# A change to a kernel

A Trainium2 kernel in raw Bass. Each change is traced through the code before it is run; then its result is given, and at the end why.

## The inputs

From the reference program:

~~~python
D_MODEL = 1024
BATCH = 1
SEQ = 512
DEPTH = 2
DEC_BATCH = 8
DEC_SEQ = 8
PAST_LEN = 256
PAGE_SIZE = 128
N_A = DEPTH // 2
N_B = DEPTH - N_A
CONV_W = 31
N_HEADS = 16
N_KV = 4
GROUP = N_HEADS // N_KV
HEAD_DIM = D_MODEL // N_HEADS
KV_W = N_KV * HEAD_DIM
Q_W = N_HEADS * HEAD_DIM
L_CMP = 32
STRIDE = 16
CMP_R = L_CMP // STRIDE
CMP_HID = 2 * HEAD_DIM
L_SEL = 64
TOP_N = 16
WINDOW = 512
Q_BLK = 128
D_FF = (8 * D_MODEL + 3 * 256 - 1) // (3 * 256) * 256
N_MOD = 6 * DEPTH + 4
EPS = 1e-6
FORCE = 1e3
NEG = -1e30
kernel_name = 'yoco_conformer_nsa_decoder_step'
~~~

The reference program's inputs, by name, type and shape:

~~~text
x_prompt: float32 [1, 512, 1024]
x_sample: float32 [8, 8, 1024]
cache_kv: float32 [20, 128, 4, 4, 64]
page_table: int32 [8, 2]
state_win: float32 [8, 256, 2, 4, 64]
state_conv: float32 [1, 8, 30, 1024]
c_prompt: float32 [1, 1024]
c_sample: float32 [8, 1024]
w_ada: float32 [1024, 16384]
b_ada: float32 [16384]
norm_g: float32 [2, 2, 1024]
conv_w_pw1: float32 [1, 1024, 2048]
conv_b_pw1: float32 [1, 2048]
conv_w_dw: float32 [1, 31, 1024]
conv_b_dw: float32 [1, 1024]
conv_ln_g: float32 [1, 1024]
conv_ln_b: float32 [1, 1024]
conv_w_pw2: float32 [1, 1024, 1024]
ffn_w_up: float32 [2, 1024, 5632]
ffn_w_down: float32 [2, 2816, 1024]
kv_norm_g: float32 [1024]
w_kv: float32 [1024, 1536]
w_cmp1: float32 [2, 32, 64, 128]
w_cmp2: float32 [2, 128, 64]
pe_cmp: float32 [2, 32, 64]
nsa_w_in: float32 [1, 1024, 1072]
nsa_w_o: float32 [1, 1024, 1024]
final_norm_g: float32 [1024]
~~~

## The kernel

This version passes the check below. Parts that the changes do not touch are left out, as marked.

~~~python
from contextlib import ExitStack
import concourse.bass as bass
from concourse import mybir
F32 = mybir.dt.float32
F32R = mybir.dt.float32r
I32 = mybir.dt.int32
ACT = mybir.ActivationFunctionType
ALU = mybir.AluOpType
AX = mybir.AxisListType
P = 128
D = 1024
DC = D // P
# ... lines 13 to 19 left out
NP = FF // P
# ... lines 21 to 24 left out
NH, NKV, G, HD = 16, 4, 4, 64
# ... lines 26 to 35 left out
SLOPES = [2.0 ** (-8.0 * (h + 1) / NH) for h in range(NH)]
# ... lines 37 to 41 left out
UNITS = []
# ... lines 43 to 55 left out
U_FFN = [len(UNITS), 0]
# ... lines 57 to 60 left out
UNITS += [("in", 0, DC, _m * P, P) for _m in range(DC)] + [("in", 0, DC, D, 3 * NH)]
# ... lines 62 to 70 left out
class Pair:
    def __init__(self, s, layer, c_, i, count, nth):
        self.s, self.layer, self.c, self.i = s, layer, c_, i
        self.first, self.last = i == 0, i == count - 1
        self.p = CH0[c_] + CH[c_] - count + i
        self.n = NP * layer + self.p
        self.before = u_down(layer, c_) - 1
        slot = self.before % RING
        first_buf, first_set = (1 if slot < 2 else 0), (1 if slot < 2 else 0)
        self.buf = (first_buf + i) % 2
        self.nth = nth[self.buf]
        nth[self.buf] += 1
        self.a, self.d, self.b = [(0, 1, 2), (4, 5, 3)][(first_set + i) % 2]
        s2, s1, s0 = [2 * ((self.before - back) % RING) for back in (2, 1, 0)]
        self.blocks = [6, s2, s2 + 1, s1, s1 + 1, s0]
        self.freed_at = [self.before - 2, self.before - 1, self.before - 1, self.before, self.before, self.before + 1]
def _pairs():
    out, nth = [], [0, 0]
    for layer in range(2):
        for c_ in range(len(CH)):
            count = CH[c_] - (PLAIN_PAIRS if c_ == 0 else 0)
            for i in range(count):
                out.append(Pair(len(out), layer, c_, i, count, nth))
    return out
PAIRS = _pairs()
def section(layer, c_):
    return [q for q in PAIRS if (q.layer, q.c) == (layer, c_)]
PART_OF_PRODUCT = [1, 1, 2, 3, 4, 5, 6]
PRODUCT_OF_PART = [2, 3, 4, 5, 6, 7]
STRIP = 512
N_STRIP = 16 * D // STRIP
# ... lines 102 to 121 stand in the diff
SMP_BACK = [3, 8, 8, 10, 12, 12, 14, 15]
def KVI(n):
    return PROMPTS[n]
# ... lines 125 to 130 left out
    for x_ in range(0, steps, 2):
# ... lines 132 to 135 left out
def _attention_plan():
    plan, items = [], []
    def put(m):
        plan.append(m)
        if m[0] == "prod" and m[2] == len(_blocks(m[1])) - 1:
            items.append(m[1])
            plan.append(("out", m[1], 0))
    for j in range(len(PROMPTS) + 1):
# ... lines 144 to 158 left out
        while n_old < len(old) or n_smp < len(smp):
            if n_smp < len(smp) and (n_smp * max(len(old), 1) < n_old * len(smp) * (2 if j == SMP_BACK[-1] else 1) or n_old == len(old)):
                rest.append(smp[n_smp])
                n_smp += 1
            else:
                rest.append(old[n_old])
# ... lines 165 to 168 left out
            put(m)
    return plan, items
# ... lines 171 to 182 stand in the diff
            out += todo.pop(0)
        out.append(m)
    return out + [m for ms in todo for m in ms]
# ... lines 186 to 188 left out
SLOT = {m: k for k, m in enumerate(m for m in ATT if m[0] in ("score", "cmp", "s_score"))}
TURN = {m: k for k, m in enumerate(m for m in ATT if m[0] in TURNS)}
PBUF = {m: k % 4 for k, m in enumerate(m for m in ATT if m[0] == "turn")}
PROD = {m: k for k, m in enumerate(m for m in ATT if m[0] == "prod")}
assert ITEMS == list(range(len(PROMPTS)))
# ... lines 194 to 202 left out
def build(nc, a, o, c):
    ctx = ExitStack()
    with ctx:
        sems = {}
        def S(name):
            if name not in sems:
                sems[name] = ctx.enter_context(nc.semaphore(name))
            return sems[name]
        base = [(nc.sbuf_base + 31) // 32 * 32]
        def at(name, shape, off, dt=F32):
            return nc.alloc_sbuf_tensor_at(name, shape, dt, offset=off)
# ... lines 214 to 254 left out
        rR = region(16896)
        raw = at("raw", [P, RING + 1, DC, P], rR)
        PTs = at("PTs", [P, 7, P], rR)
        Ps = at("Ps", [P, 2, 2, NKS], rR + 5632)
# ... lines 259 to 262 left out
        at_6 = [rW + 3 * DC * P * 4, rW + 16384 + 3 * DC * P * 4, rR + 3 * DC * P * 4,
# ... lines 264 to 273 left out
        rA = region(RING_ADA * 4 * STRIP * 4)
        ada = at("ada", [P, RING_ADA, 4, STRIP], rA)
        rX = rA + RING_ADA * 4 * STRIP * 4 - half_k
        assert 2 * 4 * STRIP * 4 + rA <= rX
        Th = [at(f"Th{i}", [P, 4, HT], tF + i * half_k, F32R) for i in range(3)]
        Tl = [at(f"Tl{i}", [P, 4, HT], off_, F32R) for i, off_ in enumerate((tF + 4 * half_k, tF + 3 * half_k, rX))]
        Tf = [at(f"Tf{i}", [P, 4, HT], off_) for i, off_ in enumerate((tF + 4 * half_k, tF + 3 * half_k, rX))]
# ... lines 281 to 284 left out
        Cb.append(at("C2", [P, 2 * NKV, 2, HD], rR + 3 * DC * P * 4))
# ... lines 286 to 291 left out
        gates = at("gates", [P, 4, NH, 3], o3)
# ... lines 293 to 296 left out
        assert o3 + 1312 <= rA + RING_ADA * 4 * STRIP * 4
# ... lines 298 to 300 left out
        expd = at("expd", [3 * NH, 3, P], rH + 34816)
        PT = [at(f"PT{i}", [P, G * P], off_) for i, off_ in enumerate((o2, o2 + 2048, rH + 34816, rW + 30720))]
# ... lines 303 to 308 left out
        Cs = [at(f"Cs{i}", [P, 2, 512], off_) for i, off_ in enumerate((rW + 10240, rW + 18432, rR + 10752))]
        Cw = [at(f"Cw{i}", [P, 2, 512], off_) for i, off_ in enumerate((rW + 14336, rW + 22528, rT))]
# ... lines 311 to 315 left out
        Z = [at(f"Z{i}", [P, 4, HT], off_) for i, off_ in enumerate((rT, rR2))]
# ... lines 317 to 322 left out
        rG = region(2 * D * 4)
        stage = at("stage", [P, 2, D], rG)
        yrows = at("yrows", [P, 3, D], rF)
# ... lines 326 to 332 stand in the diff
        ident = place("ident", [P, P])
        ones = place("ones", [P, P])
# ... lines 335 to 337 left out
        badaT = at("badaT", [P, P], rB)
        w2t = at("w2t", [P, 2, HD], rB)
        cpad = place("cpad", [P, DC, 32])
# ... lines 341 to 353 left out
        slk = place("slk", [P, NH])
# ... lines 355 to 357 left out
        badaL = place("badaL", [P, 4 * len(LATE)])
        assert base[0] <= nc.sbuf_usable_end, (base[0], nc.sbuf_usable_end)
        ps = ctx.enter_context(nc.psum_tensor("ps", [P, 8, 512], F32))
# ... lines 361 to 382 left out
        tile_done, tile_free = S("tile_done"), S("tile_free")
        ada_in = [S(f"ada_in{i}") for i in range(3)]
# ... lines 385 to 390 stand in the diff
             "down0": a["ffn_w_down"][0], "down1": a["ffn_w_down"][1]}
        wada = a["w_ada"].rearrange("(c p) n -> p c n", p=P)
        def load_unit(sp, u):
            name, r0, K, c0, w = UNITS[u]
            slot = u % RING
            src = W[name][r0:r0 + K * P, :].rearrange("(c p) n -> p c n", p=P)
            sp.dma_start(raw[:, slot, 0:K, 0:w], src[:, :, c0:c0 + w]).then_inc(raw_in[slot], 16)
        def load_pair(sp, q):
# ... lines 399 to 404 stand in the diff
            if n < ADA_LATE:
                eng.wait_ge(ada_in[n % RING_ADA], 16 * (n // RING_ADA + 1))
            else:
                eng.wait_ge(ada_in[ada_at(n)], 16 * (ADA_LATE // RING_ADA + (n - ADA_LATE) // 2 + 1))
        def load_ada(sp, n):
            if n >= RING_ADA:
                sp.wait_ge(ada_used, n - RING_ADA + 1 if n < ADA_LATE + 2 else n - 1)
            c0, k0 = ORDER[n // 2] * STRIP, n % 2 * 4
            landed = ada_in[ada_at(n)]
            sp.dma_start(ada[:, ada_at(n)], wada[:, k0:k0 + 4, c0:c0 + STRIP]).then_inc(landed, 16)
# ... lines 415 to 445 left out
        def _(sp):
            sp.dma_start(ident[:], c["ident"]).then_inc(S("id_in"), 16)
            n_ada = 0
            def strips(n):
                nonlocal n_ada
                while n_ada < min(n, 2 * N_EARLY):
                    load_ada(sp, n_ada)
                    n_ada += 1
            u_next = 0
            def unit():
                nonlocal u_next
                if u_next >= RING:
                    sp.wait_ge(lo_ready, u_next - RING + 1)
                load_unit(sp, u_next)
                u_next += 1
            strips(4)
            unit()
            unit()
            strips(8)
            unit()
            strips(9)
            unit()
            strips(11)
            unit()
            strips(12)
            unit()
            strips(2 * (STRIPS_FIRST + STRIPS_AHEAD) + RING_ADA)
            for u in range(2, U_PW2):
                if u < U_PW2 - 1:
                    unit()
                strips(n_ada + 2 * STRIP_PLAN[u])
            assert n_ada == 2 * S_LN + 1
            assert u_next == U_PW2 + RING
            strips(2 * (S_PW2 + 1))
            def plain(to):
                nonlocal u_next
                while u_next < to:
                    sp.wait_ge(lo_ready, u_next - RING + 1)
                    load_unit(sp, u_next)
                    u_next += 1
            for layer in range(2):
                if layer:
                    plain(U_WO)
                    def sample_rows(b):
                        if b < 2:
                            sp.wait_ge(tile_done, U_WO)
                        elif b == 2:
                            sp.wait_ge(S("gs_dve"), 2)
                            sp.wait_ge(S("pt_pe"), TURN[("p_gates", 0, 0)] + 1)
                        else:
                            sp.wait_ge(S("pt_pe"), TURN[("s_prod", b - 3, 0)] + 1)
                        for pg in range(NPG):
                            page = sp.value_load(pgt[0:1, b * NPG + pg:b * NPG + pg + 1], min_val=0,
                                                 max_val=a["cache_kv"].shape[0] - 1)
                            n = PG // 2
                            sp.dma_start(Cs[b % 3][pg * n:(pg + 1) * n],
                                         page_rows[bass.ds(page, 1), :, :, 512:1024].rearrange("n q e f -> (n q) e f"))\
# ... lines 503 to 524 stand in the diff
                for c_ in range(len(CH)):
                    for q in section(layer, c_):
                        if q.i == 0:
                            sp.wait_ge(lo_ready, q.before)
                        elif q.i == 1:
                            sp.wait_ge(lo_ready, q.before + 1)
                        else:
# ... lines 532 to 537 stand in the diff
                        sp.wait_ge(S("part_lo"), 6 * (gone + 1))
                        sp.wait_ge(S("part_sum"), 4 * (gone + 1))
                        plain(u + 1)
                    plain(u_down(layer, c_) + DC)
            plain(NU)
            for tb in range(5):
                n = P if tb < 4 else TS
                sp.wait_ge(S("fe_act"), tb + 1)
                if tb >= 2:
                    sp.wait_ge(S("fe_dve"), tb - 1)
                dst = o["y_prompt"][0, tb * P:(tb + 1) * P, :] if tb < 4 else o["y_sample"].rearrange("b t d -> (b t) d")
                sp.dma_start(dst, final_rows(tb, n)).then_inc(S(f"y_out{tb % 2}"), 16)
            sp.wait_ge(S("y_out0"), 48)
            sp.wait_ge(S("y_out1"), 32)
        @block.gpsimd
        def _(pool):
# ... lines 554 to 567 left out
            nc.gpsimd.memset(ones[:], 1.0).then_inc(S("const"), 1)
            nc.gpsimd.memset(epst[:], EPS).then_inc(S("const"), 1)
            nc.gpsimd.memset(cpad[:], 0.0).then_inc(S("const"), 1)
            nc.gpsimd.memset(u_p[:, :, 0:CW - 1], 0.0).then_inc(S("const"), 1)
# ... lines 572 to 584 left out
            pool.wait_ge(ada_used, 2 * STRIPS_FIRST - 1)
# ... lines 586 to 614 left out
            nc.gpsimd.memset(up8[96:P, :, TP + 4 * STEPS - 8:], 0.0).then_inc(S("const"), 1)
            pool.wait_ge(S("const"), 5)
# ... lines 617 to 628 left out
            pool.wait_ge(S("const"), 5)
            add_chunk(DC - 4)
            pool.wait_ge(S("cr_ev"), 2)
            pool.dma_start(o["conv_prompt"][0, 0], stage[0:CW - 1, 0, :]).then_inc(S("cr_out"), 16)
            for t in range(NT):
# ... lines 634 to 640 stand in the diff
                pool.dma_start(tmask[:], c["tmask"]).then_inc(S("cb_in"), 16)
# ... lines 642 to 650 stand in the diff
                    pool.wait_ge(S("ct_pe"), b - 2)
                for pg in range(NPG):
                    page = pool.value_load(pgt[0:1, b * NPG + pg:b * NPG + pg + 1], min_val=0,
# ... lines 654 to 659 left out
            def through(n):
                if n == 0:
                    pool.dma_start(o["conv_sample"][0, :, 0:CW - 1 - NT, :],
                                   a["state_conv"][0, :, NT:CW - 1, :]).then_inc(S("thru"), 16)
                else:
# ... lines 665 to 672 stand in the diff
                    pool.wait_ge(S("part_sum"), 4 * (q.s + 1))
                    if c_ >= 2 and n_thru < 1 + NB:
                        through(n_thru)
# ... lines 676 to 682 left out
            pool.wait_ge(S("product"), 7 * len([q for q in PAIRS if q.layer == 0]))
# ... lines 684 to 738 left out
        def _(act):
            A = nc.scalar.activation
            def split_hi(u):
# ... lines 742 to 745 left out
                if u >= RING:
                    act.wait_ge(tile_done, u - RING + 1)
# ... lines 748 to 754 stand in the diff
                    act.wait_ge(tile_done, q.freed_at[k])
                else:
                    act.wait_ge(S("product"), 7 * (q.s - 1) + PRODUCT_OF_PART[k])
                b = q.blocks[k]
                if k == 0:
                    A(bh[:, b:b + 2].rearrange("p b c n -> p (b c) n"), raw[:, 2 * q.buf], ACT.Copy).then_inc(S("part_hi"), 1)
                else:
                    src = raw[:, 2 * q.buf + 1, 4:8] if k == 5 else Sf[:, k - 1]
# ... lines 763 to 774 left out
            def strip_out(s_, turned):
                if s_ is not None:
                    act.wait_ge(ada_used, 2 * s_ + 2)
                    if s_ >= 4:
                        act.wait_ge(ada_tr, s_ - 3)
                    A(row_of(s_), strip_bank(s_), ACT.Copy).then_inc(ada_row, 1)
                if turned is not None:
                    act.wait_ge(ada_tr, turned + 1)
                    for k in range(4):
                        q = 4 * ORDER[turned] + k
                        A(mods[:, q, :], ps[:, 7, 32 * k:32 * k + 9], ACT.Identity, bias=badaT[:, q:q + 1]).then_inc(ada_ev, 1)
# ... lines 786 to 811 left out
            def whole_half(g, h, cc):
                dst = Tf[1][:, cc - 4, 0:TP - HT] if h else Tf[cc // 4 * 2][:, cc % 4, :]
                n = HT if h == 0 else TP - HT
                if h == 0 and cc == 4:
                    act.wait_ge(ada_used, ADA_LATE)
# ... lines 817 to 885 left out
            act.wait_ge(S("const"), 4)
            A(cpad[:, :, 0:1 + NB], ps[:, 6, 0:72].rearrange("p (b k) -> p k b", k=DC), ACT.Copy).then_inc(S("c_act"), 1)
# ... lines 888 to 958 left out
            for j in range(DC):
                for k in range(2):
                    u = 2 * j + k
                    if STRIP_PLAN[u] > 1:
                        strip_out(s_, s_ - 1)
# ... lines 964 to 972 left out
                    if u == 1:
                        split_hi(3)
                        strip_out(s_, None)
# ... lines 976 to 982 left out
                    if STRIP_PLAN[u]:
                        strip_out(s_, s_ - 1)
# ... lines 985 to 991 left out
            act.wait_ge(S("const"), 5)
# ... lines 993 to 1005 left out
            strip_out(s_, s_ - 1)
# ... lines 1007 to 1012 left out
            def ln_squares(h, c0, c1):
                for cc in range(c0, c1):
# ... lines 1015 to 1036 left out
            strip_out(S_LN, s_ - 1)
            for m in range(DC - 2):
                split_hi(U_PW2 + m + SPLIT_AHEAD)
                square(0, m)
                if m == 0:
                    strip_out(None, S_LN)
# ... lines 1043 to 1045 left out
            def act_pair(q):
                z, done, last = Z[q.n % 2], S("product"), q.last
                follow = None if last else PAIRS[q.s + 1]
                u = q.before + 1
                def taken(k, bank, at_):
                    act.wait_ge(done, 7 * q.s + k)
                    A(z[:, at_], ps[:, bank, 0:HT], ACT.Copy).then_inc(S("z_copy"), 1)
                act.wait_ge(S("ff_lo"), q.n if q.first else q.n - 1)
                if q.n % NP == PLAIN_PAIRS:
                    act.wait_ge(S("t_lo"), 4 * q.layer + 4)
                taken(1, q.a, 0)
# ... lines 1057 to 1062 stand in the diff
                if follow:
                    part_hi(follow, 1)
                taken(4, q.a, 1)
# ... lines 1066 to 1083 left out
            def ffn(layer):
                g = 2 * layer
                act.wait_ge(S("n_lo"), 17 * (1 if layer == 0 else 3))
                u0, q0, first = U_FFN[layer], NP * layer, section(layer, 0)[0]
# ... lines 1088 to 1101 left out
                if layer == 0:
                    strip_out(S_PW2, None)
                inner_hi(layer, 1)
                silu(1)
                part_hi(first, 0)
                inner_hi(layer, 3)
                high(1)
                part_hi(first, 1)
                part_hi(first, 2)
                silu(2)
                inner_hi(layer, 2)
                part_hi(first, 3)
                part_hi(first, 4)
                high(2)
                if layer == 0:
                    strip_out(None, S_PW2)
# ... lines 1118 to 1168 left out
            def rows_out(k):
# ... lines 1170 to 1176 left out
                    act.wait_ge(S("cr_out"), 16 * (1 + NT))
                dst = stage[0:n, tb % 2, 512 * g3:512 * g3 + 512] if g3 < 2 else winst[0:n, tb % 2, :]
                A(dst, src, ACT.Copy).then_inc(S("rt_ev"), 1)
# ... lines 1180 to 1186 stand in the diff
                    split_hi(u + SPLIT_AHEAD)
                act.wait_ge(tile_done, u + 1)
                A(halves(qT[:, t, :]), tile(u), ACT.Identity, scale=qsc[:, t:t + 1]).then_inc(S("q_act"), 1)
# ... lines 1190 to 1193 left out
            A(t2[0:3 * NH, 0, :], t2[0:3 * NH, 0, :], ACT.Sigmoid).then_inc(S("q_act"), 1)
# ... lines 1195 to 1202 left out
            def evacuate(m):
# ... lines 1204 to 1207 left out
                if what == "turn":
                    if freed(m):
                        act.wait_ge(S("pv"), freed(m))
                    K = NCP if x_ == 0 else P
# ... lines 1212 to 1233 left out
            for at_, m in enumerate(ATT):
# ... lines 1235 to 1256 left out
                elif what == "q_row":
                    act.wait_ge(ada_used, 2 * N_EARLY + DC * (n + 1))
                    if n:
                        act.wait_ge(ada_tr, N_EARLY + n)
# ... lines 1261 to 1263 left out
                if at_ == SPLIT_WO:
                    smp_done(act)
                    A(Oh[:, :, TP:T], oTs[:], ACT.Copy).then_inc(S("os_hi"), 1)
                if at_ in WO_AT:
                    for m_ in WO_AT[at_]:
# ... lines 1269 to 1280 left out
        def _(dve):
# ... lines 1282 to 1291 left out
            def coefficients(k, n):
                g0, sh, sc = NORMS[k]
                if 2 * sh in ORDER:
# ... lines 1295 to 1440 left out
            def add_squares(c0, c1):
                V.tensor_tensor(sqb[:, c0, :], sqb[:, c0, :], sqb[:, c1, :], ALU.add).then_inc(S("st_a0"), 1)
            for cc in (0, 4):
# ... lines 1444 to 1449 left out
                if cc == 0:
# ... lines 1451 to 1453 left out
                    V.tensor_copy(badaT[:], ps[:, 7, 384:512]).then_inc(S("vec_dve"), 1)
# ... lines 1455 to 1506 left out
            dve.wait_ge(S("const"), 4)
# ... lines 1508 to 1529 left out
            def gated(j, at_):
                if (j, at_) in GLU_AT:
                    glu(GLU_AT[j, at_])
                    if 2 <= GLU_AT[j, at_] < DC - 1:
                        tap_tiles(GLU_AT[j, at_])
            for j in range(DC - 3):
# ... lines 1536 to 1552 left out
                def tap_loop(k0, k1):
                    with dve.Fori(0, (k1 - k0) // per) as i:
                        for k in range(k0, k0 + per):
# ... lines 1556 to 1559 left out
                cuts = [0] + [at_ for (j_, at_) in sorted(GLU_AT) if j_ == j and at_] + [7]
                for c0, c1 in zip(cuts, cuts[1:]):
                    if c0:
                        gated(j, c0)
                    tap_loop(3 + c0 * per, 3 + c1 * per)
# ... lines 1565 to 1600 left out
            def part_lo(q, k):
                dve.wait_ge(S("part_hi"), 6 * q.s + k + 1)
                b = q.blocks[k]
                if k == 0:
                    V.tensor_tensor(bl[:, b:b + 2].rearrange("p b c n -> p (b c) n"), raw[:, 2 * q.buf],
                                    bh[:, b:b + 2].rearrange("p b c n -> p (b c) n").bitcast(F32), ALU.subtract).then_inc(S("part_lo"), 1)
                else:
                    src = raw[:, 2 * q.buf + 1, 4:8] if k == 5 else Sf[:, k - 1]
                    V.tensor_tensor(bl[:, b], src, bh[:, b].bitcast(F32), ALU.subtract).then_inc(S("part_lo"), 1)
# ... lines 1610 to 1616 stand in the diff
                    V.tensor_tensor(Sf[:, 0], up[:, 0:4], up[:, 4:8], ALU.add).then_inc(done, 1)
                elif k == 2:
                    dve.wait_ge(done, 4 * q.s + 1)
# ... lines 1620 to 1661 left out
            def dve_pair(q):
                z, done, u = Z[q.n % 2], S("product"), q.before + 1
                follow = None if q.last else PAIRS[q.s + 1]
                if not q.first:
                    pair_tail(PAIRS[q.s - 1])
# ... lines 1667 to 1669 left out
                if not q.first:
                    pair_low(PAIRS[q.s - 1])
# ... lines 1672 to 1698 left out
            def ffn(layer):
                u0, first = U_FFN[layer], section(layer, 0)[0]
# ... lines 1701 to 1722 left out
                part_sum(first, 1)
                part_sum(first, 2)
                product(1)
                part_lo(first, 0)
                part_sum(first, 3)
                inner_lo(layer, 3)
                part_sum(first, 4)
                low(1)
                part_lo(first, 1)
# ... lines 1732 to 1763 left out
            dve.wait_ge(ada_ev, 4 * S_LN)
# ... lines 1765 to 1832 left out
            V.tensor_copy(halves(t2[0:3 * NH, 0, :]), tile(u, 3 * NH)).then_inc(tile_free, 1)
# ... lines 1834 to 1907 left out
            def evacuate(m):
# ... lines 1909 to 1912 left out
                if what == "turn":
                    if freed(m):
                        dve.wait_ge(S("pv"), freed(m))
                    K = NCP if x_ == 0 else P
# ... lines 1917 to 1937 left out
                elif what == "s_oturn":
                    q = src[0:HD, 0:P].rearrange("p (c r t) -> p c r t", c=DC, r=2)
# ... lines 1940 to 1946 stand in the diff
                if what == "score":
                    scores(n, x_)
# ... lines 1949 to 1962 left out
                elif what == "q_turn":
                    q = 4 * LATE[n]
                    dve.wait_ge(ada_tr, N_EARLY + n + 1)
                    V.tensor_tensor(mods[:, q:q + 4, :], ps[:, 7, P:2 * P].rearrange("p (k b) -> p k b", k=4)[:, :, 0:1 + NB],
                                    badaL[:, 4 * n:4 * n + 4].unsqueeze(2).to_broadcast([P, 4, 1 + NB]), ALU.add).then_inc(ada_ev, 4)
                elif m in TURN and TURN[m] % 2 == 0:
                    evacuate(m)
                if at_ == SPLIT_WO:
                    dve.wait_ge(S("os_hi"), 1)
                    V.tensor_tensor(Ol[:, :, TP:T], oTs[:], Oh[:, :, TP:T].bitcast(F32), ALU.subtract).then_inc(S("os_lo"), 1)
                if at_ in WO_AT:
                    for m_ in WO_AT[at_]:
                        split_lo(U_WO + m_)
            dve.wait_ge(ada_ev, 4 * N_STRIP)
# ... lines 1977 to 1989 left out
        def _(pe):
            M = nc.tensor.matmul
            def tr(out, in_):
                return nc.tensor.transpose(out, in_, ident[0:in_.shape[0], 0:in_.shape[0]])
            def dense(u, hi, lo, ready=None, tiles=1, midway=None, ahead=None):
# ... lines 1995 to 1998 left out
                for k in range(K):
# ... lines 2000 to 2005 left out
                    for v in range(u, u + tiles):
                        s = v % RING
                        for i, (wt, rt) in enumerate(((wh, hi), (wh, lo), (wl, hi))):
                            for h in range(2):
                                last = M(ps[0:w, 2 * s + h, 0:HT], wt[:, s, k, 0:w], rt[:, k, h * HT:(h + 1) * HT],
# ... lines 2011 to 2013 left out
            def strip_half(s_, hf):
# ... lines 2015 to 2021 left out
                for k in range(4):
                    for g in range(4):
                        last = M(strip_bank(s_)[32 * g:32 * g + 32], cpad[:, 4 * hf + k, :], ada[:, ada_at(n), k, g * P:g * P + P],
                                 start=(hf == 0 and k == 0), stop=(hf == 1 and k == 3))
                last.then_inc(ada_used, 1)
            def strip(s_):
                strip_half(s_, 0)
                strip_half(s_, 1)
            convs = 0
            def turn_strip(s_):
                pe.wait_ge(ada_row, s_ + 1)
                if convs:
                    pe.wait_ge(S("cs_ev"), convs)
                if s_:
                    pe.wait_ge(ada_ev, 4 * s_)
                tr(ps[:, 7, 0:P], row_of(s_)).then_inc(ada_tr, 1)
            def sum_chunk(src, cc, done, n=DC, bank=6):
                for h in range(2):
                    last = M(ps[:, bank + h, 0:HT], ones[:], src[:, h * HT:(h + 1) * HT], start=(cc == 0), stop=(cc == n - 1))
                last.then_inc(done, 1)
            def stat_half(g, h):
                pe.wait_ge(S("st_addh"), 2 * g + h + 1)
                M(statsh(h), ones[:], half(mu, h), start=True, stop=False)
                pe.wait_ge(S("st_sqh"), 4 * g + 2 * h + 2)
                M(statsh(h), ones[:], half(t2[:, (DC - 1) % 2], h), start=False, stop=True).then_inc(S("st_ck"), 1)
            def block_of(u, k, h, hi, lo, K):
                s = u % RING
                for i, (wt, rt) in enumerate(((wh, hi), (wh, lo), (wl, hi))):
                    last = M(ps[:, 2 * s + h, 0:HT], wt[:, s, k, :], rt[:, k, h * HT:(h + 1) * HT],
                             start=(k == 0 and i == 0), stop=(k == K - 1 and i == 2))
                return last
            def last_pair(g, hi, lo):
                u0 = end_unit(g)
                K = UNITS[u0][2]
# ... lines 2056 to 2096 left out
            def block_in(bk):
                n = xi_rows[bk]
                pe.wait_ge(S(f"xi_in{ROW_BUF[bk]}"), 16)
                if ROW_BANK[bk] in ROW_BANK[:bk]:
                    before = max(k for k in range(bk) if ROW_BANK[k] == ROW_BANK[bk])
                    if before < 5:
                        pe.wait_ge(S("xi_dve"), before + 1)
                    pe.wait_ge(S("xi_act"), before + 1 if before < 5 else 2 * before - 3)
# ... lines 2105 to 2110 left out
            pe.wait_ge(S("const"), 4)
# ... lines 2112 to 2219 left out
            turn_strip(s_ - 1)
            for h in range(2):
                pe.wait_ge(S("ln_mu"), 2)
                for cc in range(DC):
                    pe.wait_ge(S("ln_sq"), DC * h + cc + 1)
                    last = M(ps[:, 4 + h, 0:HT], ones[:], half(sqb[:, cc], h), start=(cc == 0), stop=(cc == DC - 1))
                last.then_inc(S("ln_ss"), 1)
            pe.wait_ge(S("cr_ev"), 2)
            strip(S_LN)
            def first_pw2():
# ... lines 2230 to 2242 left out
                turn_strip(S_LN)
# ... lines 2244 to 2258 left out
            def banks_back(u, last):
                for q in (PAIRS[last.s - 1], last):
# ... lines 2261 to 2267 left out
            def seven(q):
# ... lines 2269 to 2272 left out
                for j, (blk, right, bank) in enumerate(terms):
                    pe.wait_ge(S("part_lo"), 6 * q.s + PART_OF_PRODUCT[j])
                    if q.first:
                        if j == 0:
                            pe.wait_ge(tile_free, q.before - (q.before % RING > 0))
                        elif j == 2:
                            pe.wait_ge(tile_free, q.before + (q.before % RING == 1))
                    elif q.i == 1:
                        if j == 0:
                            pe.wait_ge(tile_free, q.before + 1)
# ... lines 2283 to 2297 left out
                    if q.first and q.c == 0 and j in (2, 3, 5, 6):
                        pe.wait_ge(S("t_lo"), 4 * q.layer + {2: 1, 3: 2, 5: 4, 6: 3}[j])
                    for k in range(4):
                        if isinstance(right, int):
                            hi, lo = Th[right][:, k], Tl[right][:, k]
                        else:
                            k0, c0 = right
                            hi, lo = Hh[:, k0 + k, c0:c0 + HT], Hl[:, k0 + k, c0:c0 + HT]
                        for i, (wt, rt) in enumerate(((bh, hi), (bh, lo), (bl, hi))):
                            last = M(ps[:, bank, 0:HT], wt[:, blk, k], rt, start=(j in (0, 1, 2, 6) and k == 0 and i == 0),
                                     stop=(k == 3 and i == 2), skip_group_check=(j in (3, 4, 5)))
                    last.then_inc(S("product"), 1)
            def ffn(layer):
                first_three(2 * layer)
                for p in range(RING, 2 * PLAIN_PAIRS):
                    dense(U_FFN[layer] + p, Hh, Hl)
                    if layer == 0 and p == RING:
                        turn_strip(S_PW2)
# ... lines 2316 to 2321 stand in the diff
                            after=section(layer, c_)[-1])
            ffn(0)
# ... lines 2324 to 2338 left out
            def cmp_hidden(g2):
# ... lines 2340 to 2345 left out
                for t, cp in enumerate((CPk, CPv)):
                    for j in range(LC // 2):
                        last = M(ps[:, 6 + t, 0:n], w1s[t][:, j, :], cp[:, j % 8, 0:rows_, j // 8:j // 8 + NCS],
                                 start=(j == 0), stop=(j == LC // 2 - 1))
                    last.then_inc(S("hs_pe"), 1)
            def cmp_keys(g2):
                n = 4 * NKV * NCS
                pe.wait_ge(S("hc"), 2 if g2 == 0 else 5)
                M(ps[0:HD, 6, 0:n], w2t[:, 0, :], t2[:, 1, 0:n], start=True, stop=True).then_inc(S("kc_pe"), 1)
            def cmp_prompt():
# ... lines 2356 to 2358 left out
                for t in range(2):
                    for j in range(LC // 2):
                        last = M(ps[:, 6 + t, 0:G * NCP], w1s[t][:, j, :],
# ... lines 2362 to 2364 left out
            def cmp_prompt_out():
                pe.wait_ge(S("hc"), 8)
                M(ps[0:HD, 6, 0:G * NCP], w2t[:, 0, :], hps[:, 0, 0:G * NCP], start=True, stop=True).then_inc(S("kc_pe"), 1)
                for h in range(NKV):
                    last = M(ps[0:NCP, 7, h * HD:(h + 1) * HD], hps[:, 1, h * NCP:(h + 1) * NCP], w2t[:, 1, :],
# ... lines 2370 to 2402 left out
            def scores(n, a):
# ... lines 2404 to 2408 left out
                for par in range(2):
                    rows_ = slice(64 * par, 64 * par + 64)
                    keys = kvT if kv % 2 == par else Ksw
                    last = M(ps[:, 2 * (k % 2) + par, 0:L], qT[rows_, 2 * kv + a // 2, P * i:P * i + P],
                             keys[rows_, 2 * br + kv // 2, 0:L], start=True, stop=True)
                last.then_inc(S("sc_pe"), 1)
            def cmp_scores(n):
# ... lines 2416 to 2419 left out
                for g in range(G):
                    rows_ = slice(64 * (g % 2), 64 * (g % 2) + 64)
                    last = M(ps[:, 2 * (k % 2) + g % 2, g // 2 * NCP:(g // 2 + 1) * NCP], qT[rows_, 2 * kv + g // 2, P * i:P * i + P],
# ... lines 2423 to 2429 left out
            def turn(m):
# ... lines 2431 to 2437 left out
                K = P if br < 2 else NCP
# ... lines 2439 to 2442 left out
            def product(n, x_):
# ... lines 2444 to 2450 left out
                K = P if br < 2 else NCP
                for par in range(2):
                    last = M(ps[64 * par:64 * par + 64, 6, 0:2 * P], v,
# ... lines 2454 to 2466 left out
            def s_scores(b):
# ... lines 2468 to 2474 left out
                for br in range(2):
                    for kv in range(NKV):
                        b64, o32 = 64 * (kv % 2), 32 * kv
                        M(ps[o32:o32 + 32, bank + br, 0:PAST], q[kv],
                          KT[b64:b64 + 64, br, kv // 2].rearrange("p e q -> p (e q)"), start=True, stop=True)
                    for kv in range(NKV):
                        b64, o32 = 64 * (kv % 2), 32 * kv
                        M(ps[o32:o32 + 32, bank + br, PAST:NKS], q[kv], kvT[b64:b64 + 64, 2 * br + kv // 2, TP:T],
                          start=True, stop=True)
                for kv in range(NKV):
                    b64, o32 = 64 * (kv % 2), 32 * kv
                    last = M(ps[o32:o32 + 32, bank, NKS:NKS + NCS], q[kv], kcT_s[b64:b64 + 64, kv // 2, b, :],
                             start=True, stop=True)
                last.then_inc(S("sc_pe"), 1)
            def s_turn(m):
# ... lines 2490 to 2494 left out
                for kb in range(3):
                    K = P if kb < 2 else TS
# ... lines 2497 to 2500 left out
            def s_product(b):
# ... lines 2502 to 2507 left out
                for x_ in range(7):
                    for kv in range(NKV):
# ... lines 2510 to 2517 left out
                        last = M(ps[o32, bank, 384:384 + HD], lhs, rhs, start=(x_ == 0), stop=(x_ == 6))
                last.then_inc(S("pt_pe"), 1)
            def late_piece(l, k):
# ... lines 2521 to 2529 stand in the diff
                b = m[1]
                turned(pe, ("s_prod", b, 0))
# ... lines 2532 to 2537 left out
            for m in ATT:
# ... lines 2539 to 2557 left out
                elif what == "s_gates":
# ... lines 2559 to 2561 left out
                    for br in range(3):
                        last = M(ps[:, bank, TS * br:TS * br + TS], expd[:, br, :], t2[0:3 * NH, 0, TP:T], start=True, stop=True)
                    last.then_inc(S("pt_pe"), 1)
                elif what == "p_gates":
                    bank = free_turn(m)
                    for i in range(4):
                        last = tr(ps[:, bank, 48 * i:48 * i + 48], t2[0:3 * NH, 0, P * i:P * i + P])
                    last.then_inc(S("pt_pe"), 1)
                elif what == "q_piece":
                    late_piece(n, x_)
                elif what == "q_turn":
                    pe.wait_ge(ada_row, N_EARLY + n + 1)
                    tr(ps[:, 7, P:2 * P], q_row[:]).then_inc(ada_tr, 1)
                elif what == "vc":
# ... lines 2576 to 2579 left out
                    for e_ in range(2):
                        for h in range(NKV):
                            q = NCS * (NKV * (2 * n + e_) + h)
                            last = M(ps[32 * n:32 * n + NCS, bank, e_ * 256 + HD * h:e_ * 256 + HD * h + HD],
# ... lines 2584 to 2615 left out
def shape_constants():
# ... lines 2617 to 2634 left out
    expd = np.zeros((3 * NH, 3, P))
    for h in range(NH):
# ... lines 2637 to 2662 left out
~~~

## The check

Each version is built for the chip and then run in the instruction-level simulator with its race detector on. The run must end, and the outputs must be finite and agree with the reference within bounds. A version can fail by a data race, a semaphore race, a deadlock, NaN or inf, wrong values, a read of memory that it has not written, or a refusal by the build. The simulator fills memory that was never written with NaN and refuses most reads of bytes that still belong to an earlier tile.

## Change 1, to the kernel above

~~~diff
--- before.py
+++ after.py
@@ -102,20 +102,25 @@
 STRIPS_FIRST = 4
 ROW_BUF = [0, 1, 2, 3, 4, 5, 6]
 ROW_BANK = [0, 1, 2, 0, 1, 2, 2]
-ORDER = [0, 2, 1, 3] + list(range(4, 12)) + [24, 25, 26, 27] + list(range(12, 16))
+ORDER = [0, 2, 1, 3] + list(range(4, 12)) + [24, 25, 26, 27] + list(range(12, 16)) + list(range(28, N_STRIP))
 N_EARLY = len(ORDER)
-LATE = list(range(16, 24)) + list(range(28, N_STRIP))
+LATE = list(range(16, 24))
 assert sorted(ORDER + LATE) == list(range(N_STRIP))
 def mod_ready(*which):
     return 4 * (1 + max(ORDER.index(2 * m + e) for m in which for e in range(2)))
 STRIPS_AHEAD = 1
 STRIP_PLAN = [0, 0, 1, 1] + [1, 1, 1, 1] + [1, 1, 1, 1] + [1, 0] + [1, 0]
 STRIPS_TAIL = 1
-S_LN, S_PW2 = N_EARLY - 2, N_EARLY - 1
+STRIPS_FFN = 6
+S_LN, S_PW2 = N_EARLY - STRIPS_FFN, N_EARLY - STRIPS_FFN + 1
+STRIP_AFTER = {4 * i: S_PW2 + 1 + i for i in range(STRIPS_FFN - 2)}
+STRIP_ROW = {s_ + 1: n for s_, n in STRIP_AFTER.items()}
+STRIP_TURNED = {s_ + 2: n for s_, n in STRIP_AFTER.items()}
 ADA_LATE = 2 * S_LN
 assert len(STRIP_PLAN) == U_PW2
 assert STRIPS_FIRST + STRIPS_AHEAD + sum(STRIP_PLAN) + STRIPS_TAIL == S_LN
 RING_ADA = 3
+PIECES = 4
 PROMPTS = [(0, 1), (0, 3), (1, 3), (1, 1), (2, 1), (0, 2), (2, 3), (0, 0),
            (3, 3), (1, 0), (1, 2), (2, 0), (2, 2), (3, 1), (3, 2), (3, 0)]
 SMP_FRONT = [2, 6, 7, 9, 10, 11, 12, 13]
@@ -171,12 +176,9 @@
 def _with_late_strips(plan):
     todo = []
     for l in range(len(LATE)):
-        if l:
-            todo.append([("q_turn", l - 1, 0)])
-        todo += [[("q_piece", l, 0), ("q_piece", l, 1)]] if l else [[("q_piece", l, 0)], [("q_piece", l, 1)]]
-        todo += [[("q_piece", l, k)] for k in range(2, 8)]
+        todo += [[("q_piece", l, k)] for k in range(DC)]
         todo[-1].append(("q_row", l, 0))
-    todo.append([("q_turn", len(LATE) - 1, 0)])
+        todo += [[], [], [("q_turn", l, 0)], []]
     out = []
     for m in plan:
         if m[0] == "prod" and todo:
@@ -326,7 +328,7 @@
         Sf = at("Sf", [P, 4, 4, P], rG)
         P2 = at("P2", [P, 8, 2 * NKV, TP // 16], rG)
         vc_s = at("vc_s", [P, 2, NKV, HD], rG)
-        q_ada = at("q_ada", [P, RING_ADA, STRIP], rG + 2048)
+        q_ada = [at(f"q_ada{i}", [P, STRIP], off_) for i, off_ in enumerate((rG + 2048, rG + 4096, rG + 6144, rR + 14848))]
         q_row = at("q_row", [P, P], o3 + 1312)
         assert o3 + 1312 + 512 <= rA + RING_ADA * 4 * STRIP * 4
         taps4 = at("taps4", [P, 2, 4, STEPS, 32], rG)
@@ -385,6 +387,9 @@
         pair_in = [S(f"pair_in{i}") for i in range(2)]
         ada_used, ada_row, ada_tr, ada_ev = S("ada_used"), S("ada_row"), S("ada_tr"), S("ada_ev")
         x_upd = S("x_upd")
+        piece_in = [(ada_in[0], 16 * (ADA_LATE // RING_ADA + N_EARLY - S_LN)), (ada_in[1], 16 * (ADA_LATE // RING_ADA + N_EARLY - S_LN)),
+                    (ada_in[2], 16 * (ADA_LATE // RING_ADA))]
+        piece_in += [(pair_in[i], 32 * (1 + max(q.nth for q in PAIRS if q.layer == 0 and q.buf == i))) for i in range(1)]
         W = {"pw1": a["conv_w_pw1"][0], "pw2": a["conv_w_pw2"][0], "kv": a["w_kv"],
              "in": a["nsa_w_in"][0], "wo": a["nsa_w_o"][0],
              "up0": a["ffn_w_up"][0], "up1": a["ffn_w_up"][1],
@@ -399,6 +404,8 @@
             src = W[f"up{q.layer}"].rearrange("(c p) n -> p c n", p=P)
             for part, c0 in enumerate((q.p * P, FF + q.p * P)):
                 sp.dma_start(raw[:, 2 * q.buf + part], src[:, :, c0:c0 + P]).then_inc(pair_in[q.buf], 16)
+        def pair_landed(q):
+            return 32 * (q.nth + 1) + (16 * len(range(3, DC * len(LATE), PIECES)) if q.layer and q.buf == 0 else 0)
         def ada_at(n):
             return n % RING_ADA if n < ADA_LATE else (n - ADA_LATE) % 2
         def wait_ada(eng, n):
@@ -503,22 +510,22 @@
                                 .then_inc(S(f"s_in{b % 3}"), 16)
                         sp.dma_start(Cw[b % 3][:], win_rows[b]).then_inc(S(f"s_in{b % 3}"), 16)
                     def late_piece(n):
-                        if n < RING_ADA:
+                        if n < PIECES:
                             sp.wait_ge(S("kv_out0"), 16 * (5 + NB))
                             sp.wait_ge(S("kv_out1"), 16 * 4)
                         else:
-                            sp.wait_ge(ada_used, 2 * N_EARLY + n - RING_ADA + 1)
+                            sp.wait_ge(ada_used, 2 * N_EARLY + n - PIECES + 1)
                         c0, k0 = LATE[n // DC] * STRIP, n % DC
-                        sp.dma_start(q_ada[:, n % RING_ADA], wada[:, k0, c0:c0 + STRIP]).then_inc(ada_in[n % RING_ADA], 16)
+                        sp.dma_start(q_ada[n % PIECES][:], wada[:, k0, c0:c0 + STRIP]).then_inc(piece_in[n % PIECES][0], 16)
                     for b in range(3):
                         sample_rows(b)
-                    for n in range(RING_ADA):
+                    for n in range(PIECES):
                         late_piece(n)
                     for what, n, x_ in ATT:
                         if what == "s_prod" and n + 3 < NB:
                             sample_rows(n + 3)
-                        elif what == "q_piece" and DC * n + x_ + RING_ADA < DC * len(LATE):
-                            late_piece(DC * n + x_ + RING_ADA)
+                        elif what == "q_piece" and DC * n + x_ + PIECES < DC * len(LATE):
+                            late_piece(DC * n + x_ + PIECES)
                     sp.wait_ge(S("pt_pe"), TURN[("s_prod", NB - 1, 0)] + 1)
                     plain(U_WO + RING)
                 plain(u_down(layer, 0))
@@ -532,6 +539,8 @@
                             sp.wait_ge(S("part_lo"), 6 * (q.s - 1))
                             sp.wait_ge(S("part_sum"), 4 * (q.s - 1))
                         load_pair(sp, q)
+                        if q.s in STRIP_AFTER:
+                            strips(2 * (STRIP_AFTER[q.s] + 1))
                     for u in range(u_down(layer, c_), u_down(layer, c_) + RING):
                         buf = u % RING // 2
                         gone = [q for q in section(layer, c_) if q.buf == buf][-1].s
@@ -634,7 +643,7 @@
                 pool.dma_start(o["conv_sample"][0, :, CW - 1 - NT + t, :], stage[NB * t:NB * t + NB, 1, :]).then_inc(S("cr_out"), 16)
             def constants():
                 pool.wait_ge(ada_ev, 4 * N_EARLY)
-                pool.wait_ge(S("const"), 7)
+                pool.wait_ge(S("const"), 6)
                 pool.dma_start(w2t[:], a["w_cmp2"].rearrange("t e d -> e t d")).then_inc(S("cb_in"), 16)
                 pool.dma_start(distc[:], c["distc"]).then_inc(S("cb_in"), 16)
                 pool.dma_start(maskc[:], c["maskc"]).then_inc(S("cb_in"), 16)
@@ -642,9 +651,9 @@
                 pool.dma_start(tabc[:], c["tabc"]).then_inc(S("cb_in"), 16)
                 for h in range(NH):
                     if h:
-                        pool.wait_ge(S("const"), 7 + 2 * h)
+                        pool.wait_ge(S("const"), 6 + 2 * h)
                     nc.gpsimd.memset(qsc[64 * (h % 2):64 * (h % 2) + 64, h // 2:h // 2 + 1], -SCALE / SLOPES[h]).then_inc(S("const"), 1)
-                    pool.wait_ge(S("const"), 7 + 2 * h + 1)
+                    pool.wait_ge(S("const"), 6 + 2 * h + 1)
                     nc.gpsimd.memset(slk[:, h:h + 1], SLOPES[h]).then_inc(S("const"), 1)
             def pages(b):
                 if b >= 3:
@@ -665,8 +674,7 @@
                     pool.dma_start(wss[n - 1, 0:PAST, :],
                                    a["state_win"][n - 1].rearrange("s t h d -> s (t h d)")).then_inc(S("thru"), 16)
             pool.wait_ge(S("cr_out"), 16 * (1 + NT))
-            for at_, first, n in ((0, LATE[0], 8), (8, LATE[8], 4)):
-                nc.gpsimd.tensor_copy(badaL[:, 4 * at_:4 * (at_ + n)], badaT[:, 4 * first:4 * (first + n)]).then_inc(S("const"), 1)
+            nc.gpsimd.tensor_copy(badaL[:], badaT[:, 4 * LATE[0]:4 * (LATE[-1] + 1)]).then_inc(S("const"), 1)
             n_thru = 0
             for c_ in range(len(CH)):
                 for q in section(0, c_):
@@ -748,7 +756,7 @@
                 A(wh[:, u % RING, 0:K, 0:w], raw[:, u % RING, 0:K, 0:w], ACT.Copy).then_inc(hi_ready, 1)
             def part_hi(q, k):
                 if k in (0, 5):
-                    act.wait_ge(pair_in[q.buf], 32 * (q.nth + 1))
+                    act.wait_ge(pair_in[q.buf], pair_landed(q))
                 else:
                     act.wait_ge(S("part_sum"), 4 * q.s + k)
                 if q.first:
@@ -1057,6 +1065,10 @@
                 if not q.first:
                     act_high(PAIRS[q.s - 1])
                 part_hi(q, 5)
+                if q.s in STRIP_ROW:
+                    strip_out(STRIP_ROW[q.s], None)
+                if q.s in STRIP_TURNED:
+                    strip_out(None, STRIP_TURNED[q.s])
                 if follow:
                     part_hi(follow, 0)
                 taken(3, q.b, 3)
@@ -1180,7 +1192,7 @@
                 if g3:
                     A(vrow[0:n, tb, g3 - 1].rearrange("p h d -> p (h d)"), src[:, 256:512], ACT.Copy).then_inc(S("rt_ev"), 1)
             norm3_hi()
-            act.wait_ge(S("const"), 7 + 2 * NH)
+            act.wait_ge(S("const"), 6 + 2 * NH)
             for t in range(DC):
                 u = U_IN + t
                 if u + SPLIT_AHEAD < U_WO:
@@ -1610,7 +1622,7 @@
             def part_sum(q, k):
                 gate, up = raw[:, 2 * q.buf], raw[:, 2 * q.buf + 1]
                 done = S("part_sum")
-                dve.wait_ge(pair_in[q.buf], 32 * (q.nth + 1))
+                dve.wait_ge(pair_in[q.buf], pair_landed(q))
                 if q.s:
                     dve.wait_ge(S("part_lo"), 6 * (q.s - 1) + 1 + k)
                 if k == 1:
@@ -1940,7 +1952,7 @@
                     V.tensor_copy(oTs[0:HD, :, NT * n:NT * n + NT], q[:, :, 0])
                     V.tensor_copy(oTs[HD:P, :, NT * n:NT * n + NT], q[:, :, 1]).then_inc(S("pt_dve"), 1)
             dve.wait_ge(S("cb_in"), 16 * 5)
-            dve.wait_ge(S("const"), 7 + 2 * NH)
+            dve.wait_ge(S("const"), 6 + 2 * NH)
             dve.wait_ge(S("kc_dve"), 7)
             for at_, m in enumerate(ATT):
                 what, n, x_ = m
@@ -2316,6 +2328,10 @@
                 for c_ in range(len(CH)):
                     for q in section(layer, c_):
                         seven(q)
+                        if q.s in STRIP_AFTER:
+                            strip(STRIP_AFTER[q.s])
+                        if q.s in STRIP_ROW:
+                            turn_strip(STRIP_ROW[q.s])
                     def ready(cc):
                         pe.wait_ge(S("ff_lo"), NP * layer + CH0[c_] + cc + 1)
                     updated(u_down(layer, c_), ah, al, 1 + 2 * layer if c_ == len(CH) - 1 else None, ready, 1,
@@ -2521,9 +2537,10 @@
                 n = DC * l + k
                 if k == 0 and l:
                     pe.wait_ge(ada_ev, 4 * (N_EARLY + l))
-                pe.wait_ge(ada_in[n % RING_ADA], 16 * (ADA_LATE // RING_ADA + (2 if n % RING_ADA < 2 else 0) + n // RING_ADA + 1))
+                landed, before = piece_in[n % PIECES]
+                pe.wait_ge(landed, before + 16 * (n // PIECES + 1))
                 for g in range(4):
-                    last = M(ps[32 * g:32 * g + 32, 7, 0:P], cpad[:, k, :], q_ada[:, n % RING_ADA, g * P:g * P + P],
+                    last = M(ps[32 * g:32 * g + 32, 7, 0:P], cpad[:, k, :], q_ada[n % PIECES][:, g * P:g * P + P],
                              start=(k == 0), stop=(k == DC - 1))
                 last.then_inc(ada_used, 1)
             def s_out_turn(m):
~~~

### Trace

1. Hunks in order.
- `ORDER` gains strips 28..31 and `LATE` shrinks to 16..23. New names are `STRIPS_FFN`, `STRIP_AFTER`, `STRIP_ROW`, `STRIP_TURNED` and `PIECES`.
- `_with_late_strips` gets new slots, some of them empty.
- `q_ada` becomes four 2048-byte tensors, the fourth at `rR + 14848`.
- `piece_in` and `pair_landed` reuse `ada_in[0..2]` and `pair_in[0]`.
- SP late pieces run four deep, and SP loads early strips after some pairs.
- Pool: one `badaL` copy instead of two, so `const` counts drop by one.
- ACT: pair waits, and `strip_out` inside `act_pair`.
- DVE: pair waits and `const`.
- PE: `strip` and `turn_strip` after `seven`, and late piece waits.

2. Constants. N_STRIP = 16*1024/512 = 32. ORDER holds 4+8+4+4+4 = 24 and LATE holds 8, so the sorted assert holds. S_LN = 18, S_PW2 = 19 and ADA_LATE = 36 are unchanged. The plan sum 4+1+12+1 = 18 holds. STRIP_AFTER = {0:20, 4:21, 8:22, 12:23}, STRIP_ROW = {1:20, 5:21, 9:22, 13:23}, STRIP_TURNED = {2:20, 6:21, 10:22, 14:23}. FF = 2816 and NP = 22. Raw slots `RING + 1` hold 2*2 pair halves, so RING is 3. `range(RING, 2 * PLAIN_PAIRS)` suggests a few plain pairs; that constant is not printed. Layer 0 should reach s = 14 comfortably.

3. SP strips. Before the FFN, n_ada goes 13 + 24 = 37, then 40. After pair 0, `strips(42)` loads n = 40 and 41. Is a slot reused too soon? n = 40 uses slot (40-36)%2 = 0, last held by n = 38. Its wait is `n - 1` = 39, which is the count after half 38. n = 41 waits for 40. The middle load n = 44 waits for 43, and the last, n = 47, waits for 46. Each names the previous holder's read. PE waits for n = 40 on `ada_in[0]` at 16*(12+2+1) = 240; n = 36, 38 and 40 are late fills 1, 2 and 3, so the count matches.

4. Does SP block in a cycle? At s = 4 it waits for `ada_used` 41 and 42, given by `strip(20)` after `seven(0)`. That needs only pair 0 and n = 40 and 41, already issued. At s = 12 it waits for strip 22, after `seven(8)`; same shape. At s = 0 it waits for 40 from strip 19, which PE issues no later than `turn_strip(S_PW2)`, before any pair.

5. Do the ACT and PE insertions lock? PE order is seven(0), strip(20), seven(1), turn_strip(20), seven(2). ACT in `act_pair(1)` waits for `ada_used` 42, which PE gives before seven(1). PE's turn waits for `ada_row` 21, which ACT gives after products of pair 1 that PE has already issued. ACT in `act_pair(2)` waits for `ada_tr` 21, which precedes seven(2). PE's turn also needs `ada_ev` 80, from `strip_out(None, S_PW2)` in ACT's ffn. Turn 21 needs 84, from act_pair(2). Turn 23 needs 92, from act_pair(10). No cycle appears.

6. PSUM. With RING 3, unit tiles use banks 0..5 and pairs use a, d, b in 0..5. Turns use bank 7. `strip_bank` and `row_of` are left out. Could strip 20 meet ACT's read of turn 19? The last product of seven(0) waits for all six `part_lo` of pair 0, including `part_hi(q, 5)` in act_pair(0), which follows that read on ACT's FIFO queue. Turn 20 is read in act_pair(2) before that pair's `taken(3`, and seven(3) and seven(4) come later, so strip 21 is behind it. Statistics in banks 6 and 7 come with the last chunk, after s = 14 if step 2's count holds.

7. Storage of the early strips in the FFN. Slots 0 and 1 end at rA+16384. HT = 288, so half_k = 4608 and rX = rA+19968; the printed assert keeps `Tl[2]` clear of both slots. Attention tensors over rA come after the last early strip, behind the wait of `constants` for `ada_ev` 96. No printed FFN tensor covers those slots.

8. `ada_ev` and `badaT`. ACT adds 4 per early strip, 96 in all. `constants` waits for `4 * N_EARLY` = 96 before `w2t` overwrites `badaT`, which closes the new bias reads. The late strips add 32, giving 128 = 4*N_STRIP for DVE's last wait. `coefficients` now finds strip 28 in ORDER; its hidden wait would be at most 96, reached in layer 0.

9. `const`. Five memsets plus one copy make 6. qsc for h waits for 6+2h and slk for 6+2h+1. The total is 6+32, and ACT and DVE wait for 6+2*NH. `badaL[:]` is 32 columns and `badaT[:, 64:96]` is 32 columns, so the shapes agree.

10. Late piece semaphores. `ada_in[0]` and `ada_in[1]` get 12 + 6 = 18 fills each; the base is 16*(12+24-18) = 288. `ada_in[2]` gets 12. Piece 3 uses `pair_in[0]` with base 32 times the layer 0 loads. Pieces 3, 7, .., 63 number 16, so `pair_landed` adds 256 for layer 1 on buffer 0. Can two increments mix? Piece n waits for `ada_used` 48+n-3, the read of piece n-4, whose landing PE had waited for. The Trainium skill's DMA page warns that two DMAs in flight on one semaphore can fill each other's count; here the pieces on one semaphore are serial. The two halves of one pair share it too, but their wait asks for the full 32. Layer 1 pair loads come after the WO units, behind PE's whole ATT loop.

11. The fourth `q_ada` bytes. Ps ends at rR+5632+2*2*320*4 = rR+10752, Cs[2] ends at rR+14848, and q_ada3 ends at rR+16896, the region's end. It overlays raw slot 3 (12288..16384) and C2. SP issues it after `sample_rows(2)`, whose waits include the `p_gates` turn; PE completes in order, so C2's matmul readers are finished. Layer 0's last pair in raw slot 3 is long consumed. Raw slot 3 is refilled only by layer 1 pairs, after all pieces. Units use slots 0..2. Whether a hidden attention tensor sits at rR+14848 cannot be seen in lines 303 to 322.

12. The plan. Each late strip takes 8 pieces with the row on the last, then empty, empty, turn, empty: 96 slots against about 97. An empty list adds nothing when popped. The row precedes the turn, and the turn precedes piece (l+1, 0), which waits for `ada_ev` 4*(24+l+1), DVE's turn read. ACT's row waits for 48+8(n+1). Loads run four ahead: the first four, then x+4 up to 63, so each is issued once. SP's `p_gates` wait still precedes the pieces, and the first piece stays at the first prod. `WO_AT` is not printed.

13. Every count balances and no cycle is found. The riskiest new access is the fourth piece buffer over raw slot 3; `sp.wait_ge(S("pt_pe"), TURN[("p_gates", 0, 0)] + 1)` closes it for the printed tensors. What stays open is the hidden `row_of`, `strip_bank` and the tensors over rR. The forecast is a pass.

Verdict before the run: it passes the check (chance of passing: 77 in 100).

### Result

The version passed the check. It also gave the right result on a Trainium2 chip.

## Why change 1 passed

A near version failed with a data race:

~~~text
RaceCondition: Single-core race (core 0)
READ(q_ada0_143) without proper synchronization with prior op WRITE(q_ada0_143) that updates ada_in0 to 304, but this READ only waited on ada_in0 >= 288. The prior op is SDMA packets on HWDGE queue of SP (qSPDynamicHW) engines 0,1,2,3,4,5,6,7,8,9,10,11,12,13,14,15 (#179 on engine 0).
Prior Instruction I-631 :  SP DMACopy wait:S[kv_out1]>=64 out=[dt.float32@q_ada0_143_set:[[512, 128], [1, 512]]] in=[dt.float32@in_w_ada_dram_set+8192:[[16384, 128], [1, 512]]] queue=qSPDynamicHW mode=Copy oob_is_err=True cce_op=AluOpType.bypass single_packet=False ant_dge_precooked=True  update:S[ada_in0]+=16
[cut]
~~~

From that version to this one:

~~~diff
--- before.py
+++ after.py
@@ -388,5 +388,5 @@
         ada_used, ada_row, ada_tr, ada_ev = S("ada_used"), S("ada_row"), S("ada_tr"), S("ada_ev")
         x_upd = S("x_upd")
-        piece_in = [(ada_in[0], 16 * (ADA_LATE // RING_ADA + 2)), (ada_in[1], 16 * (ADA_LATE // RING_ADA + 2)),
+        piece_in = [(ada_in[0], 16 * (ADA_LATE // RING_ADA + N_EARLY - S_LN)), (ada_in[1], 16 * (ADA_LATE // RING_ADA + N_EARLY - S_LN)),
                     (ada_in[2], 16 * (ADA_LATE // RING_ADA))]
         piece_in += [(pair_in[i], 32 * (1 + max(q.nth for q in PAIRS if q.layer == 0 and q.buf == i))) for i in range(1)]
~~~

The place most easily broken is the base count for the late pieces. The early group now runs through index 23 of `ORDER`, where it ended at index 19 before, so halves 36 to 47 (indices 18 to 23) put six loads on `ada_in[0]` and six on `ada_in[1]`, after 12 each from the first 36 halves. Half 46 therefore brings `ada_in[0]` to 16*18 = 288, and late piece 0 to 304. The line `16 * (ADA_LATE // RING_ADA + N_EARLY - S_LN)` gives base 16*(12+6) = 288, so PE's wait for piece 0 is 304.

The near version kept `+ 2`, right when `N_EARLY - S_LN` was 2. Its base was 224 and piece 0 waited for 240, already met by strip loads. The message fits: I-631 writes `q_ada0` with column offset 8192 = 16*512, strip 16 and k 0, which is piece 0, raising `ada_in0` to 304. The 288 it credits to the reader is likely PE's earlier wait for half 46, 16*(12+5+1). The reader's id is cut; it is likely the matmul of piece 0.

The rule comes from the code and the message: the wait must name the total that includes its own load. The Trainium skill's DMA page adds that only the full increment means the data landed.

The trace in hindsight. Step 10 decided it: it recounted 12 + 6 = 18 fills, base 288, which is exactly the term the near version had wrong, and step 3 had the strip waits right. Step 13 ranked the fourth piece buffer as riskiest, while the near version broke on the piece base. Steps 6, 11 and 12 rest partly on left-out lines: `strip_bank`, `row_of`, the hidden tensors over `rR`, and the number of products behind "about 97". The pass settles for the simulator that these produce no race or deadlock, and the chip result was right as well.

To carry over. When loads move between groups that share a DMA semaphore, recount every increment made before the later group starts and check that its base wait follows; a literal such as `+ 2` that encoded the old split goes stale and, where the earlier group has grown as here, leaves the wait already met.
